# A change to a kernel

A Trainium2 kernel in raw Bass. Each change is traced through the code before it is run; then its result is given, and at the end why.

## The inputs

From the reference program:

~~~python
D_MODEL = 1024
BATCH = 1
SEQ = 512
DEPTH = 1
DEC_BATCH = 8
DEC_SEQ = 4
PAST_LEN = 4096
PAGE_SIZE = 128
H_A = 4
DV_A = D_MODEL // H_A
DK_A = DV_A // 2
CHUNK = 64
F_BIAS_LO = 3.0
F_BIAS_HI = 6.0
V_DIM = 128
H_B = D_MODEL // V_DIM
NOPE_DIM = 128
ROPE_DIM = 64
Q_LORA = 256
KV_LORA = 128
ROPE_THETA = 10000.0
Q_BLOCK = 128
SM_SCALE = (NOPE_DIM + ROPE_DIM) ** -0.5
D_FF = 2816
EPS = 1e-6
POOL_NUM = 5
POOL_DEN = 4
IN_SPLITS = (H_A * DK_A, H_A * DK_A, H_A * DV_A, H_A, H_A, H_A * DV_A, Q_LORA, KV_LORA, ROPE_DIM, D_MODEL, D_MODEL)
IN_COLS = 2 * H_A * DK_A + 2 * H_A * DV_A + 2 * H_A + Q_LORA + KV_LORA + ROPE_DIM + 2 * D_MODEL
kernel_name = "mlstm_mla_macaron_sandwich_step"
~~~

The reference program's inputs, by name, type and shape:

~~~text
x_prompt: float32 [1, 512, 1024]
x_sample: float32 [8, 4, 1024]
cache_kv_latent: float32 [1, 320, 128, 128]
cache_k_rope: float32 [1, 320, 128, 64]
state_mlstm_C: float32 [1, 8, 4, 256, 128]
state_mlstm_n: float32 [1, 8, 4, 128]
state_mlstm_m: float32 [1, 8, 4]
page_table: int32 [8, 32]
norm_ffn1_pre: float32 [1, 1024]
norm_ffn1_post: float32 [1, 1024]
w_ffn1_gu: float32 [1, 1024, 5632]
w_ffn1_down: float32 [1, 2816, 1024]
norm_mix_pre: float32 [1, 1024]
norm_mix_post: float32 [1, 1024]
w_in: float32 [1, 1024, 5576]
b_gates: float32 [1, 8]
w_uq: float32 [1, 256, 1536]
norm_q_lat: float32 [1, 256]
norm_kv_lat: float32 [1, 128]
w_uk: float32 [1, 128, 8, 128]
w_uv: float32 [1, 128, 8, 128]
norm_mlstm_h: float32 [1, 1024]
w_out: float32 [1, 1024, 1024]
norm_ffn2_pre: float32 [1, 1024]
norm_ffn2_post: float32 [1, 1024]
w_ffn2_gu: float32 [1, 1024, 5632]
w_ffn2_down: float32 [1, 2816, 1024]
~~~

## The kernel

This version passes the check below. Parts that the changes do not touch are left out, as marked.

~~~python
from contextlib import ExitStack
import concourse.bass as bass
from concourse import mybir
F32 = mybir.dt.float32
F32R = mybir.dt.float32r
I32 = mybir.dt.int32
ACT = mybir.ActivationFunctionType
ALU = mybir.AluOpType
AX = mybir.AxisListType
P = 128
D = 1024
KD = D // P
SEQ = 512
NB, TS = 8, 4
NS = NB * TS
T = SEQ + NS
HT = T // 2
# ... lines 18 to 20 left out
HB = 8
# ... lines 22 to 31 left out
NT = SEQ // P
HT_T = HB * TS
SBUF_START, SBUF_END = 16512, 229344
# ... lines 35 to 58 left out
IN_ORDER = ([("ckv", 0), ("key", 0), ("cq0", 0), ("cq1", 0)] + [(n, k) for k in range(KD - 1) for n in ("o", "ga")]
# ... lines 60 to 65 left out
IN_KIND = [n for n, _ in IN_ORDER]
# ... lines 67 to 70 left out
TANH_AT = {}
STAGED_AT = {}
SPILL_AT = {}
for _i, (_n, _k) in enumerate(IN_ORDER):
    if _n in GATES:
        TANH_AT[_i] = len(TANH_AT)
    if _n in ("ga", "gb"):
        STAGED_AT[_i] = len(STAGED_AT)
    if _n in ("ga", "gb") and _i < HEAD_AT[1] or _n in ("q", "k", "v0", "v1") and _k == 0:
        SPILL_AT[_i] = len(SPILL_AT)
GA_AT = [IN_ORDER.index(("ga", k)) for k in range(KD)]
# ... lines 82 to 87 stand in the diff
    def __init__(self, banks):
        self.banks, self.n, self.at = banks, 0, {}
    def plan(self, names, trips=1):
        names = list(names)
        assert trips == 1 or len(names) % 2 == 0
        for k, name in enumerate(names):
            assert name not in self.at
            self.at[name] = (self.n + k, len(names))
        self.n += len(names) * trips
    def index(self, name, trip):
        first, per = self.at[name]
        return first + per * trip if isinstance(trip, int) else trip * per + first
    def bank(self, name):
        return self.banks[self.at[name][0] % 2]
# ... lines 102 to 104 left out
    def filled(self, name, trip=0):
        return self.index(name, trip) + 1
    def taken(self, name, trip=0):
        return self.index(name, trip) + 1
def layer(nc, xT, w_gu1, w_dn1, w_in, w_out, w_gu2, w_dn2, w_pair, w_uv, vecs_d, consts_d, c0, m0_d, pages_d,
          key_t, lat, yT, ckv_out, kr_out, pC_out, pm_out, sC_out, sm_out):
    x_mid = nc.dram_tensor("x_mid", (P, KD, T), F32, kind="Internal").ap()
    g_mid = nc.dram_tensor("g_mid", (len(SPILL_AT), P, T), F32, kind="Internal").ap()
    weights = {"gu1": w_gu1, "dn1": w_dn1, "in": w_in, "out": w_out, "gu2": w_gu2, "dn2": w_dn2}
    with ExitStack() as ctx:
        def sem(name):
            return ctx.enter_context(nc.semaphore(name))
        cursor = [SBUF_START]
# ... lines 118 to 122 left out
        def at(name, shape, where, dt=F32):
            assert where + size(shape) <= SBUF_END, (name, where + size(shape) - SBUF_END)
            return nc.alloc_sbuf_tensor_at(name, shape, dt, offset=where)
        def put(name, shape, dt=F32):
            t = at(name, shape, cursor[0], dt)
            cursor[0] += size(shape)
            return t
        RAW_AT = cursor[0]
        raw = put("w_raw", [P, 2, UNIT])
        raw_r, raw_f = at("w_raw_r", [P, 2 * UNIT], RAW_AT, F32R), at("w_raw_f", [P, 2 * UNIT], RAW_AT)
        W_HI_AT = cursor[0]
        whi = put("w_hi", [P, 2, UNIT], F32R)
        W_LO_AT = cursor[0]
        wlo = put("w_lo", [P, 2, UNIT], F32R)
        w_pair1 = [at(f"w_pair1{i}", [P, 2 * QW], b + size([P, UNIT])) for i, b in enumerate((W_HI_AT, W_LO_AT))]
        GT_AT = cursor[0]
        gt = put("gt", [P, 2, T])
        SG_AT = cursor[0]
        sg = put("sg", [P, 2, T])
# ... lines 142 to 147 stand in the diff
        rt = put("rt", [P, T])
        rpre = put("rpre", [P, T])
        s2_lo = at("s2_lo", [P, QW], cursor[0], F32R)
        rpost = put("rpost", [P, T])
        s1_lo = at("s1_lo", [P, QW], cursor[0], F32R)
# ... lines 153 to 157 left out
        X_AT = cursor[0]
        xhi = put("x_hi", [P, KD, T], F32R)
        XL_AT = cursor[0]
# ... lines 161 to 175 left out
        W4LO_AT = cursor[0]
        w4lo = [at("w4_lo0", [P, KD // 2 * P], RT_AT, F32R), put("w4_lo1", [P, KD // 2 * P], F32R)]
        cursor[0] = Z_AT
        pg = [put("pg0", [P, 4, 4, PGW]), put("pg1", [P, 4, 4, PGW])]
        PG_END = cursor[0]
# ... lines 181 to 183 left out
        OL_AT = cursor[0]
        olat = put("olat", [P, HB, T])
        W_AT = cursor[0]
        pr = put("pr", [P, 10 * P])
        prT = put("prT", [P, 2, SEQ])
# ... lines 189 to 195 stand in the diff
        ckvT = put("ckvT", [P, T])
        krT = put("krT", [P, T])
        qr_turned = put("qr_turned", [P, SEQ])
# ... lines 199 to 206 left out
        OA_AT = cursor[0]
# ... lines 208 to 212 left out
        cursor[0] = OL_AT
        rowt = put("rowt", [4, 6, T])
        ifraw = put("ifraw", [4, 2, T])
        cursor[0] = W_AT
# ... lines 217 to 222 left out
        cursor[0] = Z_AT
        qk = put("qk", [P, 2, 2, T])
# ... lines 225 to 229 left out
        cursor[0] = W_AT
# ... lines 231 to 258 left out
        A = Ring([ctx.enter_context(nc.psum_tensor(f"bank_a{i}", [P, 512], F32)) for i in range(2)])
# ... lines 260 to 297 left out
        a_ready, a_read = sem("a_ready"), sem("a_read")
# ... lines 299 to 306 left out
        vchain, achain, pchain = sem("vchain"), sem("achain"), sem("pchain")
        g_act, h_full, h_hi_done, h_ready = sem("g_act"), sem("h_full"), sem("h_hi_done"), sem("h_ready")
        d_half, d_read = sem("d_half"), sem("d_read")
# ... lines 310 to 315 stand in the diff
        rows_clear, vtok_ones, qrope_clear = sem("rows_clear"), sem("vtok_ones"), sem("qrope_clear")
        row_abs, row_log, row_sums, row_exp = sem("row_abs"), sem("row_log"), sem("row_sums"), sem("row_exp")
        rtok_scaled, nmd_ready, e_ready, qpad_ready, akb_ready = (
# ... lines 319 to 324 left out
        pair_landed, qr_ready, qs_done = [sem(f"pair_landed{i}") for i in range(2)], sem("qr_ready"), sem("qs_done")
# ... lines 326 to 363 left out
        SQ_ADDED = dict(f1pre=0, f1post=8, mpre=14, mpost=26, f2pre=32, f2post=44)
# ... lines 365 to 368 left out
        def f32(ap):
            return ap.bitcast(F32)
# ... lines 371 to 461 left out
        HI_FIRST = [A11, A12, A22, S1, S2, S4, S3]
# ... lines 463 to 481 left out
        def _(sp):
# ... lines 483 to 557 left out
            def in_feed():
                for i in range(3, IN_N):
                    for n in range(UNIT_MM):
                        if n == 0:
                            in_unit(i + 2)
                        if n == HALF_MM and i - 1 in SPILL_AT:
                            g = SPILL_AT[i - 1]
                            if i - 1 in STAGED_AT:
# ... lines 566 to 572 stand in the diff
                for _ in range(n):
                    next(feed, None)
            for i in range(2, 5):
# ... lines 576 to 579 left out
            sp.dma_start(wp[:], w_pair[0]).then_inc(pair_landed[0], 16)
            sp.dma_start(wp_odd[:], w_pair[1]).then_inc(pair_landed[1], 16)
# ... lines 582 to 598 left out
            for p in range(HB // 2):
                dense(18)
                if p < 3:
                    sp.wait_ge(a_ready, A.filled(f"qls{p}"))
                    sp.dma_start((wp_odd if p % 2 else wp)[:], w_pair[(p + 2) % 4]).then_inc(pair_landed[p % 2], 16)
# ... lines 604 to 615 left out
            for p in range(HB // 2):
                if p == 0:
                    dense(12)
                if p + 1 < HB // 2:
                    sp.wait_ge(a_ready, A.filled(f"ql{p}1"))
                    sp.dma_start(wp[:], w_pair[p + 1]).then_inc(pair_landed[0], 16)
# ... lines 622 to 631 left out
            def spilled(i):
                g = SPILL_AT[i]
                sp.wait_ge(gate_out[g % 2], 16 * (g // 2 + 1))
# ... lines 635 to 640 left out
            sp.wait_ge(v_read, V.taken(f"o{HB - 1}"))
            sp.dma_start(st[:], c0[0]).then_inc(st_landed, 16)
            def load_gates(which, h):
# ... lines 644 to 648 left out
                else:
                    sp.dma_start(gl2[:, h % 2, :], g_mid[spilled(GB_AT[h])]).then_inc(g2_landed[h % 2], 16)
# ... lines 651 to 687 left out
        def _(pe):
# ... lines 689 to 897 left out
            def pair_products(name, norm):
# ... lines 899 to 910 left out
                for s in range(NP):
                    g = NP * q + s
                    X, Z, Y, W = (pair_banks(s)[i] for i in (0, 2, 1, 3))
# ... lines 914 to 1012 left out
            pe.wait_ge(cq_ready, 2)
            for p in range(HB // 2):
                w = wp_odd if p % 2 else wp
                pe.wait_ge(pair_landed[p % 2], 16 * (p // 2 + 1))
# ... lines 1017 to 1023 left out
                pe.wait_ge(a_read, A.taken(f"qs{p}"))
# ... lines 1025 to 1031 left out
                dense(18)
            dense(72)
            pe.wait_ge(row_exp, 1)
            blocks(bank_a("rw"), tiles_of(rows)).then_inc(a_ready, 1)
# ... lines 1036 to 1046 stand in the diff
                nc.tensor.matmul(bank_v(f"rot{p}")[:], perm, qrx[:, 0:SEQ], start=True, stop=True).then_inc(v_ready, 1)
                for e in range(2):
                    nc.tensor.matmul(bank_a(f"ql{p}{e}")[:], wp[:, 768 + e * P:768 + (e + 1) * P], qn[:, e, :],
                                     start=True, stop=True).then_inc(a_ready, 1)
            def next_query(h, late):
                p = h // 2 + 1
                if p < HB // 2:
# ... lines 1054 to 1144 left out
            pe.wait_ge(a_read, A.taken(f"qls{HB // 2 - 1}"))
            pe.wait_ge(qs_done, HB // 2)
# ... lines 1147 to 1284 left out
            pe.wait_ge(v_read, V.taken(f"o{HB - 1}"))
# ... lines 1286 to 1352 left out
        def _(act):
            own = [0]
            def link(ins):
                own[0] += 1
                ins.then_inc(achain, 1)
                act.wait_ge(achain, own[0])
# ... lines 1359 to 1395 left out
            def norm_in(norm, gain, second_half=None):
                name = dict(f1pre="gu1", mpre="in", f2pre="gu2")[norm]
                for s, (k, cols) in enumerate(STEPS[norm]):
# ... lines 1399 to 1407 left out
                    nc.scalar.activation(sq[:, n % 2, cols], x[:, k, cols], ACT.Square).then_inc(sq_written, 1)
# ... lines 1409 to 1413 left out
            def inverse_half(name, out, width, a):
                act.wait_ge(a_ready, A.filled(f"{name}{a}"))
                half = out[:, HALF[a]]
                link(nc.scalar.activation(half, A.bank(f"{name}{a}")[:, 0:HT], ACT.Ln, scale=1.0 / width, bias=eps[:]))
                nc.scalar.activation(half, half, ACT.Exp, scale=-0.5).then_inc(a_read, 1)
            def inverse_root(name, out, width):
                for a in range(2):
                    act.wait_ge(a_ready, A.filled(f"{name}{a}"))
                    ins = nc.scalar.activation(out[:, a * HT:(a + 1) * HT], A.bank(f"{name}{a}")[:, 0:HT], ACT.Ln,
                                               scale=1.0 / width, bias=eps[:])
# ... lines 1424 to 1428 left out
                for a in range(2):
                    half = out[:, a * HT:(a + 1) * HT]
                    nc.scalar.activation(half, half, ACT.Exp, scale=-0.5).then_inc(a_read, 1)
            def pair_hi_part(name, s, n):
# ... lines 1433 to 1451 left out
                nc.scalar.activation(pair_weight_hi(s, n), pair_form(s, n), ACT.Copy).then_inc(pair_hi, 1)
# ... lines 1453 to 1455 left out
            def split_h_hi(q, i):
# ... lines 1457 to 1459 left out
                nc.scalar.activation(hhi[:, k, :], hid[:, k, :], ACT.Copy).then_inc(h_hi_done, 1)
            def x_forms_hi(q):
                act.wait_ge(x_scaled, KD * (q + 1))
                for i, (k, cols) in ((0, (0, HALF[0])), (7, (KD // 2, HALF[0])), (8, (KD // 2, HALF[1]))):
                    nc.scalar.activation(xf[:, i, :, :], x[:, k:k + KD // 2, cols], ACT.Copy).then_inc(xf_hi, 1)
                    yield
                act.wait_ge(x_summed, 2 * q + 1)
                nc.scalar.activation(xf[:, 3, :, :], xf_raw[:, 4, :, :], ACT.Copy).then_inc(xf_hi, 1)
                yield
                act.wait_ge(x_summed, 2 * q + 2)
                nc.scalar.activation(xf[:, 5, :, :], xf_raw[:, 6, :, :], ACT.Copy).then_inc(xf_hi, 1)
                yield
                for n, i in enumerate((1, 9)):
                    act.wait_ge(x_formed, 2 * q + n + 1)
                    nc.scalar.activation(xf[:, i, :, :], xf_raw[:, i + 1, :, :], ACT.Copy).then_inc(xf_hi, 1)
                    yield
            def gate_up(name, norm):
# ... lines 1477 to 1488 left out
                def silu(s, half):
# ... lines 1490 to 1496 left out
                    nc.scalar.activation(sg[:, 0, HALF[half]], gate_late if half else bank, ACT.Silu).then_inc(gate_done, 1)
                def keep(s):
# ... lines 1499 to 1504 left out
                    nc.scalar.activation(kept, pair_banks(s)[0], ACT.Copy).then_inc(first_kept, 1)
# ... lines 1506 to 1541 left out
            def take_y(y, i, m, U, n, slot):
# ... lines 1543 to 1545 left out
                nc.scalar.activation(halves(sq[:, slot, :]), src, ACT.Square).then_inc(y_squared, 1)
                nc.scalar.activation(halves(col(y, i)), src, ACT.Copy).then_inc(acc_read, 1)
            def take_half(norm, y, m, U, a):
# ... lines 1549 to 1555 left out
                nc.scalar.activation(sq[:, n % 2, HALF[a]], src, ACT.Square).then_inc(half_squared, 1)
# ... lines 1557 to 1559 left out
            def square(norm, m):
                n = SQ_ADDED[norm] + m
                act.wait_ge(sq_added, n - 1)
                nc.scalar.activation(sq[:, n % 2, :], y_ffn[:, m, :], ACT.Square).then_inc(y_squared, 1)
            def square_half(norm, m, a):
                n = SQ_ADDED[norm] + m
                act.wait_ge(sq_added, n - 1)
                nc.scalar.activation(sq[:, n % 2, HALF[a]], y_ffn[:, m, HALF[a]], ACT.Square).then_inc(half_squared, 1)
            def down(name, norm):
                u0, q = STAGE[name][0], DN_STAGE[name]
                def form_hi(n):
# ... lines 1571 to 1575 left out
                    nc.scalar.activation(hi, raw_, ACT.Copy).then_inc(hf_hi, 1)
                def block_hi_part(p, n):
# ... lines 1578 to 1583 left out
                    nc.scalar.activation(block_hi[n][:], block_raw[n][:], ACT.Copy).then_inc(dn_hi, 1)
# ... lines 1585 to 1603 left out
                for p in range(4):
# ... lines 1605 to 1607 left out
                    nc.scalar.activation(rpre[:, HALF[0]], acc[2][:, 0, 0:HT], ACT.Copy).then_inc(dn_kept, 1)
# ... lines 1609 to 1612 left out
                    nc.scalar.activation(rpre[:, HALF[1]], acc[2][:, 0, 0:HT], ACT.Copy).then_inc(dn_kept, 1)
# ... lines 1614 to 1642 left out
            norm_in("f1pre", V_F1PRE)
            gate_up("gu1", "f1pre")
            down("dn1", "f1post")
# ... lines 1646 to 1656 stand in the diff
                    act.wait_ge(a_ready, A.filled(f"hs{h - 2}"))
                nc.scalar.activation(vtok[:, h % 2, 0:NT, a * P:(a + 1) * P],
                                     s_bank.rearrange("p (i n) -> p i n", i=NT), ACT.Copy)
                nc.scalar.activation(vtok[:, h % 2, NT, a * P:(a + 1) * P], o_bank[:, 0:P], ACT.Copy)\
                    .then_inc(vt_read, 1)
            def in_feed():
                for i in range(3, IN_N):
                    for n in range(UNIT_MM):
                        if n == 0:
                            hi_part(IN_U + i + 1, (i + 1) % 2, KD)
                            if i - 1 in TANH_AT:
                                tanh_gate(i - 1)
                        if n == 36 and turned_here(i - 1):
# ... lines 1670 to 1680 left out
            for n, src in enumerate((ckvraw[:], cq[:, 0, :], cq[:, 1, :])):
# ... lines 1682 to 1687 left out
            link(nc.scalar.activation(rowt[:, 1, :], rowt[:, 1, :], ACT.Exp, scale=-1.0))
# ... lines 1689 to 1691 left out
            nc.scalar.activation(krT[ROPE:P, 0:SEQ], krT[0:ROPE, 0:SEQ], ACT.Copy).then_inc(kr_ready, 1)
            act.wait_ge(a_ready, A.filled("ct"))
            nc.scalar.activation(ckvtok[:, 0:NT, :], A.bank("ct")[:].rearrange("p (i n) -> p i n", i=NT), ACT.Copy)\
# ... lines 1695 to 1700 stand in the diff
                if p:
                    act.wait_ge(qs_done, p)
                nc.scalar.activation(qxs[:], A.bank(f"qs{p}")[:, 0:3 * NS], ACT.Copy).then_inc(a_read, 1)
                dense(18)
                act.wait_ge(a_ready, A.filled(f"qls{p}"))
                for e in range(2):
                    ins = nc.scalar.activation(qlat_s[:, :, (2 * p + e) * TS:(2 * p + e + 1) * TS],
                                               A.bank(f"qls{p}")[:, e * NS:(e + 1) * NS]
                                               .rearrange("p (b t) -> p b t", b=NB), ACT.Copy)
# ... lines 1710 to 1714 left out
            nc.scalar.activation(rows[32:36, :], rowt[:, 5, :], ACT.Exp, scale=-1.0)
            for i, at_col in ((0, 50), (1, 48)):
                half = slice(i * SEQ // 2, (i + 1) * SEQ // 2)
# ... lines 1718 to 1720 left out
            dense(48)
            act.wait_ge(a_ready, A.filled("rw"))
            nc.scalar.activation(rtok[:, 0:NT, :], A.bank("rw")[:].rearrange("p (i n) -> p i n", i=NT)[:, :, 0:96],
# ... lines 1724 to 1729 stand in the diff
                if m == 2 and p:
                    act.wait_ge(qr_ready, p)
                out = qrx[:, 0:SEQ] if m == 2 else qn[:, m, :]
                nc.scalar.activation(out, A.bank(f"q{p}{m}")[:], ACT.Copy).then_inc(a_read, 1)
            def latent_queries(p):
                for e in range(2):
                    act.wait_ge(a_ready, A.filled(f"ql{p}{e}"))
                    nc.scalar.activation(ql[:, e, :], A.bank(f"ql{p}{e}")[:], ACT.Copy).then_inc(a_read, 1)
            def next_query(h, late):
                p = h // 2 + 1
                if p < HB // 2:
# ... lines 1741 to 1746 left out
            def take(h, i):
                act.wait_ge(a_ready, A.filled(f"sc{h}{i}"))
                nc.scalar.activation(piece(i), A.bank(f"sc{h}{i}")[:, 0:(i + 1) * P], ACT.Copy).then_inc(a_read, 1)
# ... lines 1750 to 1753 left out
            def turned(h, i):
                act.wait_ge(a_ready, A.filled(f"tr{h}{i}"))
# ... lines 1756 to 1769 left out
            def sample_turned(m):
# ... lines 1771 to 1773 left out
                if m % PER == 0:
                    nc.scalar.activation(probT[0:NS, m % 2, 0:P], o_bank[0:NS, 0:P], ACT.Copy).then_inc(turn_read, 1)
                else:
                    nc.scalar.activation(probT[:, m % 2, :], o_bank, ACT.Copy).then_inc(turn_read, 1)
# ... lines 1778 to 1787 left out
            for p in range(HB // 2):
                if p % 2 == 0:
                    sample_new(PER * (p // 2))
                for h in (2 * p, 2 * p + 1):
# ... lines 1792 to 1795 left out
                    expo(h, 1)
                    take(h, 2)
                    take(h, 3)
# ... lines 1799 to 1804 stand in the diff
                    turned(h, 1)
                    dense(13)
                    next_query(h, 0)
# ... lines 1808 to 1817 left out
            def head_first(h):
                act.wait_ge(a_ready, A.filled(f"bm{h}"))
                if h:
                    act.wait_ge(a_read, A.taken(f"hs{h - 1}"))
                nc.scalar.activation(nmb[:], A.bank(f"bm{h}")[:], ACT.Copy).then_inc(a_read, 1)
                act.wait_ge(a_ready, A.filled(f"bs{h}"))
                if h:
                    act.wait_ge(a_read, A.taken(f"u{h - 1}{NB - 1}"))
                nc.scalar.activation(smp[:], A.bank(f"bs{h}")[:, 0:72], ACT.Copy).then_inc(a_read, 1)
            def head_keys(h):
                act.wait_ge(a_ready, A.filled(f"kt{h}"))
# ... lines 1829 to 1832 left out
                for i in range(NT):
                    ins = nc.scalar.activation(ak[:, i, :], b[:, i * P:(i + 1) * P], ACT.Copy,
                                               scale=rtok[:, i, 64 + h:65 + h])
                ins.then_inc(a_read, 1)
                act.wait_ge(a_ready, A.filled(f"kts{h}"))
                nc.scalar.activation(ak[:, NT, :], A.bank(f"kts{h}")[:, 0:P], ACT.Copy,
                                     scale=rtok[:, NT, 64 + h:65 + h]).then_inc(a_read, 1)
# ... lines 1840 to 1864 left out
            def split_merged(k):
                act.wait_ge(merged, k + 1)
                nc.scalar.activation(xhi[:, k, :], olat[:, k, :], ACT.Copy).then_inc(xhi_done, 1)
# ... lines 1868 to 1904 left out
            for m in range(KD):
                if m != 1:
                    next_unit("out", m // 4, m % 4 if m else 1, n)
                if m == 0:
                    act.wait_ge(a_ready, A.filled(f"u{HA - 1}{NB - 1}"))
# ... lines 1910 to 1921 left out
            for k in range(KD - 1):
                y = y_ffn[:, k, HALF[1]]
                nc.scalar.activation(y, y, ACT.Copy, scale=vhalf[:, 8 + k:9 + k]).then_inc(y_scaled, 1)
# ... lines 1925 to 1928 left out
            nc.scalar.activation(sq[:, n_ % 2, HALF[1]], late_, ACT.Square).then_inc(half_squared, 1)
            nc.scalar.activation(y_ffn[:, KD - 1, HALF[1]], late_, ACT.Copy, scale=vhalf[:, 15:16]).then_inc(y_scaled, 1)
            inverse_half("f2post", rpost, D, 1)
        @block.vector
        def _(dve):
            own = [0]
            def link(ins):
                own[0] += 1
                ins.then_inc(vchain, 1)
                dve.wait_ge(vchain, own[0])
# ... lines 1939 to 1941 left out
            def lo_part(U, slot, tiles):
                dve.wait_ge(w_hi, U + 1)
                nc.vector.tensor_tensor(wlo[:, slot, 0:tiles * P], raw[:, slot, 0:tiles * P],
                                        f32(whi[:, slot, 0:tiles * P]), ALU.subtract).then_inc(w_split, 1)
            def lo_of_first(name, j):
# ... lines 1947 to 1954 left out
                nc.vector.tensor_tensor(out, raw[:, j % 2, 0:KD * P], f32(hi), ALU.subtract).then_inc(w_split, 1)
# ... lines 1956 to 1972 left out
            def add_half(norm, m, a):
                first, n_ = BY_HALF[norm]
                n, at_ = SQ_ADDED[norm] + m, first + n_ * a + m - KD + n_
                dve.wait_ge(half_squared, at_ + 1)
                dve.wait_ge(sq_added, SQ_ADDED[norm] + KD - n_)
                if at_ > first:
                    dve.wait_ge(half_added, at_)
                nc.vector.tensor_tensor(accq[:, HALF[a]], accq[:, HALF[a]], sq[:, n % 2, HALF[a]], ALU.add)\
                    .then_inc(half_added, 1)
            def norm_in(norm, gain, fresh=None):
                name = dict(f1pre="gu1", mpre="in", f2pre="gu2")[norm]
                steps = STEPS[norm]
                def add_step(s):
                    k, cols = steps[s]
                    dve.wait_ge(vchain, own[0])
                    nc.vector.tensor_tensor(x[:, k, cols], x[:, k, cols], tmp[:, cols], ALU.add).then_inc(x_new, 1)
                if norm == "f2pre":
                    lo_of_first(name, 1)
                for s in range(len(steps) + 1):
# ... lines 1992 to 2005 left out
                    if s:
# ... lines 2007 to 2009 left out
                        nc.vector.scalar_tensor_tensor(out=xlo[:, k, cols], in0=x[:, k, cols],
                                                       scalar=vecs[:, gain + k:gain + k + 1], in1=f32(xhi[:, k, cols]),
                                                       op0=ALU.mult, op1=ALU.subtract).then_inc(x_split, 1)
# ... lines 2013 to 2030 left out
            def pair_lo_part(name, s, n):
# ... lines 2032 to 2034 left out
                nc.vector.tensor_tensor(lo, pair_form(s, n), f32(hi), ALU.subtract).then_inc(pair_split, 1)
            def pair_sum(name, s, n):
# ... lines 2037 to 2039 left out
                if n == S1:
# ... lines 2041 to 2048 left out
                    nc.vector.tensor_tensor(pair_form(s, S1), a21, a22, ALU.add).then_inc(sum_made, 1)
                else:
                    if s >= 2:
                        dve.wait_ge(pair_split, 7 * (g - 1) + S3 + 1)
                    nc.vector.tensor_tensor(pair_form(s, S3), a11, a21, ALU.subtract).then_inc(sum_made, 1)
            def pair_difference(name, s, n):
                g = NP * GU_STAGE[name] + s
                a11, a12, _, _ = pair_halves(s)
                if n == S2:
# ... lines 2058 to 2061 left out
                    nc.vector.tensor_tensor(pair_form(s, S2), pair_form(s, S1), a11, ALU.subtract).then_inc(form_made, 1)
                else:
                    dve.wait_ge(sum_made, 2 * g + 2)
                    dve.wait_ge(form_made, 2 * g + 1)
                    nc.vector.tensor_tensor(pair_form(s, S4), a12, pair_form(s, S2), ALU.subtract).then_inc(form_made, 1)
# ... lines 2067 to 2070 left out
            def x_forms(q, gain):
# ... lines 2072 to 2085 left out
                nc.vector.tensor_tensor(xf_raw[:, 2, :, :], b22, xf_raw[:, 4, :, :], ALU.subtract).then_inc(x_formed, 1)
                yield
                dve.wait_ge(x_formed, 2 * q + 1)
                nc.vector.tensor_tensor(xf_raw[:, 10, :, :], b21, xf_raw[:, 2, :, :], ALU.subtract).then_inc(x_formed, 1)
# ... lines 2090 to 2102 left out
            def gate_up(name, norm, gain):
# ... lines 2104 to 2115 left out
                def product(tile, made):
# ... lines 2117 to 2124 left out
                    nc.vector.tensor_tensor(hid[:, tile, :], up, sg[:, 0, :], ALU.mult).then_inc(h_full, 1)
                def take(s, n):
                    g = NP * q + s
                    X, Y, Z, W = pair_banks(s)
                    out, add, bank, made = ((quarter, kept, Z, 2), (part, quarter, Y, 3),
# ... lines 2130 to 2141 left out
                    nc.vector.tensor_tensor(out, bank, add, ALU.add).then_inc(part_taken, 1)
# ... lines 2143 to 2225 left out
            def down(name, norm):
# ... lines 2227 to 2232 left out
                def form(i):
# ... lines 2234 to 2239 left out
                    nc.vector.tensor_tensor(out, a, b, ALU.subtract).then_inc(hf_made, 1)
                def form_lo(n):
# ... lines 2242 to 2244 left out
                    nc.vector.tensor_tensor(lo, raw_, f32(hi), ALU.subtract).then_inc(hf_split, 1)
# ... lines 2246 to 2254 left out
                def block_lo_part(p, n):
                    g = 4 * q + p
                    at_ = (HI_FIRST if p else [A11, A12, A22, S1, S2, S4, S3]).index(n)
                    dve.wait_ge(dn_made, 4 * g + 4)
                    dve.wait_ge(dn_hi, 7 * g + at_ + 1)
# ... lines 2260 to 2263 left out
                def take(p, what):
# ... lines 2265 to 2267 left out
                    out, bank, add, n = {
# ... lines 2269 to 2279 left out
                    nc.vector.tensor_tensor(out, bank, add, ALU.add).then_inc(dn_taken, 1)
# ... lines 2281 to 2336 left out
            link(nc.vector.tensor_scalar(vhalf[:, 8:16], vecs[:, V_F2POST:V_F2POST + 8], 0.5, None, ALU.mult))
# ... lines 2338 to 2344 left out
            def evict(i, a):
                kind, h_ = IN_KIND[i], slice(a * HT, (a + 1) * HT)
                if i < 3:
                    dve.wait_ge(w_used, IN_U + i + 2)
                elif a:
# ... lines 2350 to 2362 stand in the diff
                if kind == "key":
                    for out, at_row in ((kraw[0:ROPE, h_], 0), (ifraw[:, 0, h_], 64), (ifraw[:, 1, h_], 96)):
                        rows_ = slice(at_row, at_row + out.shape[0])
                        ins = nc.vector.tensor_tensor(out, src[rows_], r[rows_], ALU.mult)
                    ins.then_inc(d_read, 1)
# ... lines 2368 to 2394 stand in the diff
                    for n in range(UNIT_MM):
                        if n == 0:
                            lo_part(IN_U + i + 1, (i + 1) % 2, KD)
                        if n == 12 and i - 1 in STAGED_AT:
# ... lines 2399 to 2412 left out
            nc.vector.tensor_tensor(cq[:, 0, :], tmp[:], rpre[:], ALU.mult).then_inc(d_read, 2)
# ... lines 2414 to 2416 left out
            Z, LOG, LF, B, M, MT = range(6)
# ... lines 2418 to 2434 left out
            for k in range(2):
                nc.vector.scalar_tensor_tensor(out=cq[:, k, :], in0=cq[:, k, :], scalar=vecs[:, V_CQ + k:V_CQ + k + 1],
                                               in1=rpost[:], op0=ALU.mult, op1=ALU.mult).then_inc(cq_ready, 1)
            dve.wait_ge(c_landed, 32)
            for a in range(2):
                h_ = slice(a * HT, (a + 1) * HT)
                dve.wait_ge(v_ready, V.filled(f"kr{a}"))
# ... lines 2442 to 2445 left out
                nc.vector.tensor_tensor(krT[0:ROPE, h_], krT[0:ROPE, h_], tmp[0:ROPE, h_], ALU.add).then_inc(kr_half, 1)
# ... lines 2447 to 2449 left out
            dve.wait_ge(cq_ready, 2)
# ... lines 2451 to 2463 left out
            for p in range(HB // 2):
                dense(18)
                dve.wait_ge(v_ready, V.filled(f"rots{p}"))
# ... lines 2467 to 2482 left out
            link(nc.vector.tensor_tensor(ms[:, :, 0:1], cs[:, :, 0:1], m0, ALU.max))
            for t in range(1, TS):
                link(nc.vector.tensor_tensor(ms[:, :, t:t + 1], ms[:, :, t - 1:t], cs[:, :, t:t + 1], ALU.max))
            link(nc.vector.tensor_tensor(mt, bb, mm, ALU.add))
# ... lines 2487 to 2489 left out
            nc.vector.tensor_copy(sml[0:4, 49:50], mt[:, SEQ - 1:SEQ])
            nc.vector.tensor_copy(sml[0:4, 56:64], by_req(mt[:, SEQ:T])[:, :, TS - 1:TS].rearrange("p b t -> p (b t)"))
            nc.vector.tensor_tensor(bs, cs, ms[:, :, TS - 1:TS].to_broadcast([4, NB, TS]), ALU.subtract)
# ... lines 2493 to 2503 stand in the diff
                nc.vector.tensor_tensor(tmp[:, 0:SEQ], V.bank(f"rot{p}")[:], sin[:, 0:SEQ], ALU.mult).then_inc(v_read, 1)
                link(nc.vector.tensor_tensor(qr[:, 0:SEQ], qrx[:, 0:SEQ], cos[:, 0:SEQ], ALU.mult))
                dve.wait_ge(v_read, V.taken(f"rot{p}"))
                low, high = slice(0, ROPE), slice(ROPE, P)
                nc.vector.tensor_tensor(qr_turned[high, :], qr[low, 0:SEQ], tmp[low, 0:SEQ], ALU.add)
                link(nc.vector.tensor_tensor(qr_turned[low, :], qr[high, 0:SEQ], tmp[high, 0:SEQ], ALU.add))
                nc.vector.tensor_tensor(qr[:, 0:SEQ], qr[:, 0:SEQ], tmp[:, 0:SEQ], ALU.add).then_inc(qr_ready, 1)
            def piece(i):
                return pr[:, PR_AT[i]:PR_AT[i] + (i + 1) * P]
            def highest(h, i):
                dve.wait_ge(a_read, A.taken(f"sc{h}{i}"))
                d = piece(i)[:, i * P:(i + 1) * P]
                link(nc.vector.tensor_tensor(d, d, mask_qk, ALU.add))
# ... lines 2517 to 2522 left out
            def take_output(h):
                dve.wait_ge(v_ready, V.filled(f"o{h}"))
# ... lines 2525 to 2540 left out
            def sample_sum(m):
                g, first = m // PER, m % PER == 0
                dve.wait_ge(s_read, m + 1)
                if not first:
                    if m % PER > 1:
                        dve.wait_ge(l_ready, m - g - 1)
                    nc.vector.scalar_tensor_tensor(out=sm_l[:, m:m + 1],
                                                   in0=(sm_rs if m % PER == 1 else sm_l)[:, m - 1:m],
                                                   scalar=sm_al[:, m:m + 1], in1=sm_rs[:, m:m + 1],
                                                   op0=ALU.mult, op1=ALU.add).then_inc(l_ready, 1)
# ... lines 2551 to 2553 left out
                else:
                    dve.wait_ge(o_read, o_filled(m - 1))
                    nc.vector.scalar_tensor_tensor(out=o_acc[:], in0=o_acc[:], scalar=sm_al[:, m:m + 1],
                                                   in1=o_bank[:, 0:P], op0=ALU.mult, op1=ALU.add).then_inc(o_read, 1)
# ... lines 2558 to 2562 left out
            def sample_finish(g):
                dve.wait_ge(o_ready, o_filled(PER * g + PER - 1) + 1)
                b = SEQ + 4 * TS * g
                nc.vector.tensor_copy(olat[:, :, b:b + 4 * TS].rearrange("p h (j t) -> p j h t", j=4),
                                      o_bank[:, 0:P].rearrange("p (j h t) -> p j h t", j=4, h=HB)).then_inc(o_read, 1)
# ... lines 2568 to 2576 left out
            for p in range(HB // 2):
                if p % 2 == 0:
                    sample_new(PER * (p // 2))
                for h in (2 * p, 2 * p + 1):
                    m0, m1 = step_of(2 * h), step_of(2 * h + 1)
                    highest(h, 0)
                    highest(h, 1)
                    sample_highest(m0)
                    normalise(h, 0)
# ... lines 2586 to 2591 stand in the diff
                    dense(26)
                    sample_sum(m0)
                    sample_highest(m1)
                    dense(18)
                    take_output(h)
                    dense(13)
                    if h % 2 and p + 1 < HB // 2:
# ... lines 2599 to 2603 left out
            def head_first(h):
# ... lines 2605 to 2610 left out
                nc.vector.tensor_tensor(nms[:], smp[0:NS, 0:NS], smask_st, ALU.add).then_inc(nmd_ready, 1)
# ... lines 2612 to 2616 left out
            def head_weights(h, j):
                dve.wait_ge(e_ready, 6 * h + j + 1)
                if j < NT:
                    dve.wait_ge(v_ready, V.filled(f"s{h}{j}"))
# ... lines 2621 to 2624 left out
                else:
                    dve.wait_ge(v_ready, V.filled(f"ss{h}"))
# ... lines 2627 to 2633 left out
            def take_middle(h):
                dve.wait_ge(v_ready, V.filled(f"cm{h}"))
# ... lines 2636 to 2649 left out
            def head_divide(h, i):
# ... lines 2651 to 2653 left out
                dve.wait_ge(v_ready, V.filled(name))
# ... lines 2655 to 2662 left out
            def head_update(h, r_):
                s = st[:, r_ * 257:(r_ + 1) * 257]
                ring, ready, read = (A, a_ready, a_read) if r_ % 4 >= 2 else (V, v_ready, v_read)
                dve.wait_ge(ready, ring.filled(f"u{h}{r_}"))
                nc.vector.scalar_tensor_tensor(out=s, in0=s, scalar=smp[:, 64 + r_:65 + r_],
                                               in1=ring.bank(f"u{h}{r_}")[:, 0:257],
                                               op0=ALU.mult, op1=ALU.add).then_inc(read, 1)
# ... lines 2670 to 2674 left out
            def head_out(h):
                g = gl1[:, h % 2, :, :]
                dve.wait_ge(g1_landed[h % 2], 16 * (h // 2 + 1))
                for a in range(2):
                    k = 2 * h + a
                    if k == KD - 1:
                        dve.wait_ge(gate_staged, STAGED_AT[GA_AT[k]] + 1)
                    dve.wait_ge(v_ready, V.filled(f"h{h}{a}"))
# ... lines 2683 to 2688 left out
                dve.wait_ge(a_ready, A.filled(f"hs{h}"))
                for a in range(2):
                    k = 2 * h + a
                    for i in range(2):
                        at_ = a * P + 16 * i
# ... lines 2694 to 2700 left out
            def outputs(k):
# ... lines 2702 to 2704 left out
                else:
                    dve.wait_ge(gate_staged, STAGED_AT[GB_AT[k]] + 1)
                    g = gl2_last[:, k % 2, :]
                for a in range(2):
                    h_ = slice(a * HT, (a + 1) * HT)
                    dve.wait_ge(v_ready, V.filled(f"y{k}{a}"))
                    nc.vector.tensor_tensor(olat[:, k, h_], V.bank(f"y{k}{a}")[:, 0:HT], g[:, h_], ALU.mult)\
                        .then_inc(v_read, 1)
            def merge(k):
# ... lines 2714 to 2716 left out
                nc.vector.tensor_tensor(olat[:, k, :], olat[:, k, :], gl1[:, h % 2, k % 2, :], ALU.add).then_inc(merged, 1)
            def split_merged(k):
                dve.wait_ge(xhi_done, X_SPLIT["out"] + k + 1)
                nc.vector.tensor_tensor(xlo[:, k, :], olat[:, k, :], f32(xhi[:, k, :]), ALU.subtract).then_inc(x_split, 1)
            for h in range(HA):
# ... lines 2722 to 2749 left out
                dve.wait_ge(v_ready, V.filled(f"pc{h}"))
                dve.wait_ge(mid_ready, h + 1)
                nc.vector.tensor_tensor(pC[:, h, :], V.bank(f"pc{h}")[:, 0:257], pC[:, h, :], ALU.add).then_inc(v_read, 1)
# ... lines 2753 to 2813 left out
            def add_pair(a, j):
# ... lines 2815 to 2818 left out
                nc.vector.tensor_tensor(both, both, halves(places[j % 2][:]), ALU.add).then_inc(x_new if a else x_half, 1)
# ... lines 2820 to 2886 left out
def kernel(**inputs):
# ... lines 2888 to 2902 left out
    qa, ka, va, ip, fp, oa, cq, ckv, kr, ga, gb = [w[:, cuts[i]:cuts[i + 1]] for i in range(11)]
# ... lines 2904 to 2913 left out
    for at, name, n in ((V_F1PRE, "norm_ffn1_pre", 8), (V_F1POST, "norm_ffn1_post", 8), (V_MPRE, "norm_mix_pre", 8),
                        (V_MPOST, "norm_mix_post", 8), (V_F2PRE, "norm_ffn2_pre", 8),
                        (V_F2POST, "norm_ffn2_post", 8), (V_HN, "norm_mlstm_h", 8), (V_CQ, "norm_q_lat", 2),
                        (V_CKV, "norm_kv_lat", 1)):
# ... lines 2918 to 2955 left out
~~~

## The check

Each version is built for the chip and then run in the instruction-level simulator with its race detector on. The run must end, and the outputs must be finite and agree with the reference within bounds. A version can fail by a data race, a semaphore race, a deadlock, NaN or inf, wrong values, a read of memory that it has not written, or a refusal by the build. The simulator fills memory that was never written with NaN and refuses most reads of bytes that still belong to an earlier tile. The race detector takes semaphore waits and drains, with what follows from them, as order. Queue order serves between TensorE's matmuls and transposes, except in the row-tile case below; on another engine it does not order a compute instruction's write after an earlier compute instruction's read, whatever the distance. It also counts as data races, when nothing orders them, two engines on one PSUM bank and 32-partition quadrant, reads included; two matmuls from different row tiles of one tiling mode into one bank and quadrant; and two Pool instructions in which different Q7 cores both read or both write the same 16 partitions, the cores being counted from each operand's start partition. A wait on an engine's compute instruction covers its earlier compute instructions. Most reads of SBUF or PSUM bytes last written under another tensor's name are refused, padding included.

## Change 1, to the kernel above

~~~diff
--- before.py
+++ after.py
@@ -82,6 +82,8 @@
 GB_AT = [IN_ORDER.index(("gb", k)) for k in range(KD)]
 def turned_here(i):
     return IN_KIND[i] in ("v0", "v1") and i not in SPILL_AT
+def in_gt(i):
+    return IN_KIND[i] not in ("q", "k") or i in SPILL_AT
 def head_of(i):
     return IN_ORDER[i][1]
 class Ring:
@@ -142,6 +144,7 @@
         w3hi, w3lo = at("w3_hi", [P, KD * P], SG_AT, F32R), at("w3_lo", [P, KD * P], GT_AT, F32R)
         SQ_AT = cursor[0]
         sq = put("sq", [P, 2, T])
+        wphi, cqhi = at("wp_hi", [P, 768], SG_AT, F32R), at("cq_hi", [P, 2, T], SQ_AT, F32R)
         w_pair0 = at("w_pair0", [P, 2, 2 * QW], SQ_AT)
         accq = put("accq", [P, T])
         RT_AT = cursor[0]
@@ -189,7 +192,9 @@
         prob = put("prob", [P, 2, SEQ])
         wp_odd = at("wp_odd", [P, 1024], cursor[0])
         probT = put("probT", [P, 2, SEQ])
+        cqlo = at("cq_lo", [P, 2, T], cursor[0], F32R)
         cq = put("cq", [P, 2, T])
+        wplo = at("wp_lo", [P, 768], cursor[0], F32R)
         wp = put("wp", [P, 1024])
         qn = put("qn", [P, 2, SEQ])
         ql = put("ql", [P, 2, SEQ])
@@ -310,6 +315,7 @@
         tanh_done, gate_staged = sem("tanh_done"), sem("gate_staged")
         gate_out = [sem(f"gate_out{i}") for i in range(2)]
         head0_landed = sem("head0_landed")
+        cq_hi, cq_split, wp_hi, wp_split = sem("cq_hi"), sem("cq_split"), sem("wp_hi"), sem("wp_split")
         vt_ready, vt_read = sem("vt_ready"), sem("vt_read")
         lat_sq, lat_ready, cq_ready = sem("lat_sq"), sem("lat_ready"), sem("cq_ready")
         kr_half, kr_ready = sem("kr_half"), sem("kr_ready")
@@ -566,7 +572,7 @@
                                 sp.wait_ge(gate_staged, STAGED_AT[i - 1] + 1)
                             else:
                                 sp.wait_ge(d_read, 2 * i)
-                            sp.dma_start(g_mid[g], sq[:, g % 2, :]).then_inc(gate_out[g % 2], 16)
+                            sp.dma_start(g_mid[g], gt[:, (i - 1) % 2, :]).then_inc(gate_out[g % 2], 16)
                         yield
             feed = in_feed()
             def dense(n):
@@ -1036,11 +1042,14 @@
             four_times(bank_a("rws"), rows[:, SEQ:T]).then_inc(a_ready, 1)
             dense(48)
             def query(p, m):
-                pe.wait_ge(pair_landed[0], 16 * (3 + p))
+                pe.wait_ge(wp_split, p + 1)
+                pe.wait_ge(cq_split, 1)
                 b = bank_a(f"q{p}{m}")
                 for k in range(2):
-                    ins = nc.tensor.matmul(b[:], wp[:, k * 384 + m * P:k * 384 + (m + 1) * P], cq[:, k, 0:SEQ],
-                                           start=k == 0, stop=k == 1)
+                    at_ = slice(k * 384 + m * P, k * 384 + (m + 1) * P)
+                    for term, (w, v) in enumerate(((wphi, cqhi), (wphi, cqlo), (wplo, cqhi))):
+                        ins = nc.tensor.matmul(b[:], w[:, at_], v[:, k, 0:SEQ],
+                                               start=k == 0 and term == 0, stop=k == 1 and term == 2)
                 ins.then_inc(a_ready, 1)
             def latent_queries(p):
                 pe.wait_ge(a_read, A.taken(f"q{p}2"))
@@ -1646,11 +1655,7 @@
             norm_in("mpre", V_MPRE, lambda: take_half("f1post", y_ffn, KD - 1, IN_U - 1, 1))
             def tanh_gate(i):
                 act.wait_ge(d_read, 2 * i + 2)
-                before = [n for n in TANH_AT if n < i and n % 2 == i % 2]
-                if before:
-                    n = before[-1]
-                    act.wait_ge(gate_staged, STAGED_AT[n + 1 if IN_KIND[n] == "o" else n] + 1)
-                nc.scalar.activation(sg[:, i % 2, :], gt[:, i % 2, :], ACT.Tanh, scale=0.5).then_inc(tanh_done, 1)
+                nc.scalar.activation(gt[:, i % 2, :], gt[:, i % 2, :], ACT.Tanh, scale=0.5).then_inc(tanh_done, 1)
             def take_values(h, a):
                 act.wait_ge(vt_ready, 2 * h + a + 1)
                 if h >= 2:
@@ -1695,6 +1700,8 @@
                 .then_inc(a_read, 1)
             act.wait_ge(a_ready, A.filled("cts"))
             nc.scalar.activation(ckvtok[0:NS, NT, :], A.bank("cts")[0:NS, 0:P], ACT.Copy).then_inc(a_read, 1)
+            act.wait_ge(cq_ready, 2)
+            nc.scalar.activation(cqhi[:, :, 0:SEQ], cq[:, :, 0:SEQ], ACT.Copy).then_inc(cq_hi, 1)
             dense(24)
             for p in range(HB // 2):
                 act.wait_ge(a_ready, A.filled(f"qs{p}"))
@@ -1724,6 +1731,12 @@
                                  ACT.Copy).then_inc(a_read, 1)
             act.wait_ge(a_ready, A.filled("rws"))
             nc.scalar.activation(rtok[:, NT, :], A.bank("rws")[:, 0:96], ACT.Copy).then_inc(a_read, 1)
+            def split_pair(p):
+                act.wait_ge(pair_landed[0], 16 * (3 + p))
+                if p:
+                    act.wait_ge(a_ready, A.filled(f"q{p - 1}2"))
+                nc.scalar.activation(wphi[:], wp[:, 0:768], ACT.Copy).then_inc(wp_hi, 1)
+            split_pair(0)
             dense(48)
             def query(p, m):
                 act.wait_ge(a_ready, A.filled(f"q{p}{m}"))
@@ -1799,6 +1812,8 @@
                     sample_exp(m0)
                     expo(h, 2)
                     expo(h, 3)
+                    if h % 2 == 0 and p + 1 < HB // 2:
+                        split_pair(p + 1)
                     dense(18)
                     sample_turned(m0)
                     turned(h, 0)
@@ -2350,13 +2365,13 @@
                     dve.wait_ge(w_used, IN_U + i + 1)
                 else:
                     dve.wait_ge(d_half, i + 1)
-                    before = [n for n in range(4, i) if n % 2 == i % 2 and (n in TANH_AT or turned_here(n))]
-                    if i in SPILL_AT and i not in STAGED_AT:
-                        dve.wait_ge(gate_out[SPILL_AT[i] % 2], 16 * (SPILL_AT[i] // 2))
-                    elif before and (i in TANH_AT or turned_here(i)):
+                    before = [n for n in range(4, i) if n % 2 == i % 2 and in_gt(n)]
+                    if before and in_gt(i):
                         n = before[-1]
-                        if n in TANH_AT:
-                            dve.wait_ge(tanh_done, TANH_AT[n] + 1)
+                        if n in SPILL_AT:
+                            dve.wait_ge(gate_out[SPILL_AT[n] % 2], 16 * (SPILL_AT[n] // 2 + 1))
+                        elif n in TANH_AT:
+                            dve.wait_ge(gate_staged, STAGED_AT[n + 1 if IN_KIND[n] == "o" else n] + 1)
                         else:
                             dve.wait_ge(vt_ready, 2 * head_of(n) + n % 2 + 1)
                 src, r = acc[2 - i if i < 2 else 0][:, a, 0:HT], rpre[:, h_]
@@ -2368,27 +2383,22 @@
                     return
                 head = head_of(i)
                 out = (ckvraw[:, h_] if kind == "ckv" else cq[:, int(kind[2]), h_] if kind in ("cq0", "cq1") else
-                       sq[:, SPILL_AT[i] % 2, h_] if i in SPILL_AT and i not in STAGED_AT else
-                       qk[:, head % 2, 0, h_] if kind == "q" else qk[:, head % 2, 1, h_] if kind == "k" else
-                       gt[:, i % 2, h_])
+                       gt[:, i % 2, h_] if in_gt(i) else qk[:, head % 2, 0 if kind == "q" else 1, h_])
                 nc.vector.tensor_tensor(out, src, r, ALU.mult).then_inc(d_read, 1)
             def gate(i):
                 dve.wait_ge(tanh_done, TANH_AT[i] + 1)
                 if i in SPILL_AT:
-                    g = SPILL_AT[i]
-                    if g >= 2:
-                        dve.wait_ge(gate_out[g % 2], 16 * (g // 2))
-                    out = sq[:, g % 2, :]
+                    out = gt[:, i % 2, :]
                 elif IN_KIND[i] == "ga":
                     out = gl1[:, 1, 1, :]
                 else:
                     out = gl2_last[:, head_of(i) % 2, :]
                 if IN_KIND[i] == "ga":
-                    link(nc.vector.tensor_scalar(sg[:, 0, :], sg[:, 0, :], 0.25, 0.25, ALU.mult, ALU.add))
-                    nc.vector.scalar_tensor_tensor(out=out, in0=sg[:, 1, :], scalar=1.0, in1=sg[:, 0, :],
+                    link(nc.vector.tensor_scalar(gt[:, 0, :], gt[:, 0, :], 0.25, 0.25, ALU.mult, ALU.add))
+                    nc.vector.scalar_tensor_tensor(out=out, in0=gt[:, 1, :], scalar=1.0, in1=gt[:, 0, :],
                                                    op0=ALU.add, op1=ALU.mult).then_inc(gate_staged, 1)
                 else:
-                    nc.vector.tensor_scalar(out, sg[:, i % 2, :], 0.5, 0.5, ALU.mult, ALU.add)\
+                    nc.vector.tensor_scalar(out, gt[:, i % 2, :], 0.5, 0.5, ALU.mult, ALU.add)\
                         .then_inc(gate_staged, 1)
             def in_feed():
                 for i in range(3, IN_N):
@@ -2493,11 +2503,19 @@
             nc.vector.tensor_tensor(by_req(lf[:, 0:NS]), m0.to_broadcast([4, NB, TS]), ms, ALU.subtract)
             nc.vector.tensor_tensor(lf[:, NS:NS + NB].rearrange("p (b t) -> p b t", t=1), m0, ms[:, :, TS - 1:TS],
                                     ALU.subtract).then_inc(row_sums, 1)
+            dve.wait_ge(cq_hi, 1)
+            dve.wait_ge(a_ready, A.filled(f"qs{HB // 2 - 1}"))
+            nc.vector.tensor_tensor(cqlo[:, :, 0:SEQ], cq[:, :, 0:SEQ], f32(cqhi[:, :, 0:SEQ]), ALU.subtract)\
+                .then_inc(cq_split, 1)
             dense(72)
             dve.wait_ge(a_read, A.taken("rws"))
             nc.vector.tensor_scalar(rtok[:, 0:NT, 64:68], rtok[:, 0:NT, 64:68], DKS, None, ALU.mult)
             nc.vector.tensor_scalar(rtok[:, NT, 64:68], rtok[:, NT, 64:68], DKS, None, ALU.mult)\
                 .then_inc(rtok_scaled, 1)
+            def split_pair(p):
+                dve.wait_ge(wp_hi, p + 1)
+                nc.vector.tensor_tensor(wplo[:], wp[:, 0:768], f32(wphi[:]), ALU.subtract).then_inc(wp_split, 1)
+            split_pair(0)
             dense(48)
             def rotate(p):
                 dve.wait_ge(v_ready, V.filled(f"rot{p}"))
@@ -2586,6 +2604,8 @@
                     highest(h, 2)
                     highest(h, 3)
                     normalise(h, 1)
+                    if h % 2 == 0 and p + 1 < HB // 2:
+                        split_pair(p + 1)
                     dense(18)
                     normalise(h, 2)
                     normalise(h, 3)
~~~

### Trace

1. Hunks in order.
 - `in_gt(i)` is true for every unit except an unspilled q or k.
 - New names: `wphi` [P,768] F32R at SG_AT; `cqhi` [P,2,T] F32R at SQ_AT; `cqlo` at the offset of `cq`; `wplo` at the offset of `wp`.
 - Four semaphores: `cq_hi, cq_split, wp_hi, wp_split`.
 - SP spills from `gt[:, (i - 1) % 2, :]` instead of `sq`.
 - PE `query` uses three F32R products per k in place of one F32 product.
 - ACT: `tanh_gate` runs in place on `gt` and loses its `gate_staged` wait; `cqhi` is written; `split_pair` is called once before the heads and once at each even head with p < 3.
 - DVE: `evict` has new waits and outputs; `gate` works on `gt`; `cqlo` and `wplo` are written.

2. Space and dtype. `wphi` takes 768*4 = 3072 bytes inside sg's 2*544*4 = 4352. `cqhi` has the size of `sq`. `cqlo` and `wplo` overlay equal or larger tensors, so nothing grows. All four matmul operands are F32R. One output is 512 fp32, exactly one PSUM bank, which is the limit the Trainium skill gives in its PSUM page. Six matmuls run per group: start at k=0 term 0, stop at k=1 term 2. That is one start and one stop, in one bank.

3. Slots of `gt`. Units 4, 6, ..., 16 are `o` in slot 0; 5, 7, ..., 17 are `ga` in slot 1. Can an eviction hit live data?
 - i=4 and i=5 have an empty `before`.
 - i=6 has n=4, kind "o", not spilled: it waits `gate_staged` for `STAGED_AT[5] + 1`, and gate(5) is the last reader of slot 0.
 - i=7 has n=5, spilled as g=0: it waits `gate_out[0]` >= 16, after the DMA has read slot 1.
 - i=17 has n=15, g=5: it waits `gate_out[1]` >= 16*3.
 - A unit whose n is an unspilled v takes the `vt_ready` branch.
 Every in_gt unit from 4 on is spilled, a gate or a v, so no KeyError arises. The half a=1 follows on DVE after the same wait.

4. Does DVE wait on its own later work? `evict(6, 0)` needs gate(5), issued in step i=6 at `n == 12`. The call of `evict` in the loop is left out, but it waits `d_half` for unit 6, and SP's matching half point is `HALF_MM`. A half of the unit comes after 12 if UNIT_MM is 48. The printed lines give no sign of evict preceding n=12.

5. Does DVE wait on a DMA that SP cannot issue? The spill of unit i-1 is issued in SP's step i at `HALF_MM`; the eviction that needs it is at the earliest that of unit i+1, one step later. SP also runs ahead through `in_unit(i + 2)`, since PE needs those weights. The margin is a whole unit, and SP's waits `qls{p}` and `ql{p}1` concern PE work reached at about the same dense count. Nothing printed closes a cycle.

6. Can two DMAs on one `gate_out` semaphore be in flight? The skill's DMA page warns that shared completions fill each other's counts. Formerly writing sq[g % 2] waited for g-2.
 - ga units 5, 7, 9: evict(7) waits for DMA 0 before gate(7) makes the data of DMA 1, so these spills are serial.
 - After unit 17 (g=6), units before HEAD_AT[1] that are ga, gb or head 0 are all spilled. If 18 is g=7 in slot 0 and 19 is g=8 in slot 1, evict(19) waits g=6; evict(18) follows evict(17), which waited g=5; 20 (g=9) waits g=7.
 Consecutive spilled units alternate slots as g alternates parity. The `ga` of k=7 writes `gl1` and so lies after HEAD_AT[1]. The exact order is left out, but the chain holds for any contiguous run.

7. `gate` in place. For ga, DVE scales `gt[:, 0, :]` through `link`, then reads both slots and writes `gt[:, 1, :]` element for element. `tanh_done` at the ga covers the earlier tanh of o on ACT. ACT's tanh waits `d_read` 2*i+2, so both halves are in. The dropped wait guarded `sg`, no longer written here. SP waits `gate_staged` before reading, or `d_read` 2*i for head 0's units, which is unit i-1 complete.

8. `cqhi` over sq. ACT waits `cq_ready` 2; the scaling uses `rpost`, which comes after the sums of the squares, so earlier sq use has ended. The old spill DMAs from sq are gone. Only 0:SEQ is written and only 0:SEQ is read, under one name.

9. `cqlo` over `cq`. DVE waits `cq_hi` 1 and `A.filled("qs3")`. The first covers ACT's read; the second covers PE's sample reads of cq. DVE's own earlier writes of cq are ordered through `cq_ready` and `cq_hi`. The subtraction reads cq and writes the same addresses. Does anything read cq[0:SEQ] under its old name afterwards? The only printed main query now reads `cqhi` and `cqlo`.

10. `wp` counts. pair_landed[0]: 16 (pair 0), 32 (pair 2 after qls0), 48 (pair 0 after qls2). `split_pair(0)` waits 48. After `ql01` SP loads pair 1, 64; `split_pair(1)` at h=0 waits 64. The last, `split_pair(3)` at h=4, waits 96, from SP's p=2. PE waits `wp_split` 1, 2, 3, 4. ACT: four `wp_hi`; DVE: four `wp_split`.

11. Reuse of those buffers. The reload of `wp` waits `ql{p}1`, later on PE than all of query p; PE waited `wp_split`, DVE waited `wp_hi`, so ACT's and DVE's accesses are covered. `wphi` is rewritten after `A.filled("q{p-1}2")`, and that wait covers DVE's read too, since PE waited `wp_split`. PE's `ql` reads wp columns 768 to 1023, which `wplo` [P,768] never touches, so the name rule holds. The DMA rewrites all 1024 columns under `wp`.

12. Could `split_pair(p+1)` deadlock? ACT places it after `expo(h, 3)`, DVE after `normalise(h, 1)`, with no dependence back. The load needs `ql{p}1`, which head 2p's scores already need. ACT and DVE run it before their `dense(18)`, ahead of `next_query(h, 0)` on ACT. PE's body is left out, but its matching query should follow as ACT's does.

13. Later writers of the sg and sq bytes: ACT has waited `q32` in its query evacuation, which covers PE's last reads. Other engines' next writes there are left out. Whether four more semaphores still fit cannot be counted from the printed part.

14. Weighing. No fault was found. The riskiest new access is DVE's eviction into a `gt` slot that SP may still be spilling; `dve.wait_ge(gate_out[SPILL_AT[n] % 2], 16 * (SPILL_AT[n] // 2 + 1))` closes it. Residual risk lies in the hidden unit order and pacing, a hang or a race. The forecast is a pass.

Verdict before the run: it passes the check (chance of passing: 77 in 100).

### Result

The version passed the check. It also gave the right result on a Trainium2 chip.

## Why change 1 passed

A near version failed with a data race:

~~~text
RaceCondition: Single-core race (core 0)
WRITE(gt_56) without proper synchronization with prior op READ(gt_56) which is DVE instruction #573, but this WRITE is only synchronized with DVE instructions through #572.
Prior Instruction I-18286 : DVE TensorScalarPtr wait:S[vchain]>=23 out=[dt.float32@gt_56_set+544:[[1088, 128], [1, 544]]] in=[dt.float32@gt_56_set+544:[[1088, 128], [1, 544]], 1, dt.float32@gt_56_set:[[1088, 128], [1, 544]]] op0=AluOpType.add reverse0=False op1=AluOpType.mult reverse1=False apply_transpose=False is_tensor_scalar_addr=False is_scalar_tensor_tensor=True is_tensor_tensor_scan=False negate_second_output=False  update:S[gate_staged]++1
[cut]
~~~

From that version to this one:

~~~diff
--- before.py
+++ after.py
@@ -2371,5 +2371,7 @@
                         if n in SPILL_AT:
                             dve.wait_ge(gate_out[SPILL_AT[n] % 2], 16 * (SPILL_AT[n] // 2 + 1))
-                        elif n not in TANH_AT:
+                        elif n in TANH_AT:
+                            dve.wait_ge(gate_staged, STAGED_AT[n + 1 if IN_KIND[n] == "o" else n] + 1)
+                        else:
                             dve.wait_ge(vt_ready, 2 * head_of(n) + n % 2 + 1)
                 src, r = acc[2 - i if i < 2 else 0][:, a, 0:HT], rpre[:, h_]
~~~

The easiest place to break was `gt`. `tanh_gate` now works in place and `gate` reads `gt` instead of `sg`, so DVE becomes a late reader of slots that DVE's own `evict` refills.

Unit 4 ("o") sits in slot 0, and unit 5 ("ga") reads that slot as `in1=gt[:, 0, :]`. Evicting unit 6 overwrites it. The added `dve.wait_ge(gate_staged, STAGED_AT[n + 1 if IN_KIND[n] == "o" else n] + 1)` with n = 4 waits for that gate.

The near version gave an unspilled gate unit n no wait there. Its message names as the earlier read #573, a TensorScalarPtr with in0 and out at `gt_56_set+544`, in1 at `gt_56_set` and an update of `gate_staged`: the `ga` form in `gate`. DVE was ordered only through #572. The write is likely the next "o" eviction into slot 0; the printed part of the message does not name it.

The deciding rule is the check's, and the message confirms it: outside TensorE, queue order does not order a compute instruction's write after an earlier compute instruction's read.

Before the change, `tanh_done` sufficed for `gt`, since the tanh was its last reader there. ACT's `gate_staged` wait protected `sg`. For spilled n, the `gate_out` wait holds the slot until its DMA is done.

The trace in hindsight. The forecast was right. Step 3 decided it: i=6 waits `gate_staged` for `STAGED_AT[5] + 1`, the very wait the near version lacked. Step 14 instead ranked the `gate_out` wait as the line for the riskiest access; that line is also needed, but the near run concerns the other branch. 

Steps 4, 6, 8, 12 and 13 rested partly on left-out lines: the place of the `evict` call, the unit order after 17, the latent sums, PE's head body, and later writers and semaphore count. Step 12's claim that head 2p's scores need `ql{p}1` is not shown in print. The simulator result shows no deadlock, race or refusal from these; the separate chip run gave the right result.

To carry over. When an in-place rewrite moves an engine's late reads onto a buffer that the same engine refills, check that the refill comes behind a wait that covers the last such read, directly or through another engine that waited for it, or behind an explicit drain, since DVE queue order does not count as order here.
